# A change to a kernel

A Trainium2 kernel in Tile. Each change is traced through the code before it is run; then its result is given, and at the end why.

## The inputs

From the reference program:

~~~python
D_MODEL = 1024
BATCH = 1
SEQ = 512
DEPTH = 1
HEAD_DIM = 64
ROPE_THETA = 10000.0
NORM_EPS = 1e-6
NEG_INF = -1e30
DIFF_HEADS = 4
DIFF_V_DIM = 2 * HEAD_DIM
DIFF_WIDTH = DIFF_HEADS * DIFF_V_DIM
Q_BLOCK = 128
NSA_HEADS = 8
NSA_KV_GROUPS = 2
NSA_HEADS_PER_GROUP = NSA_HEADS // NSA_KV_GROUPS
NSA_WIDTH = NSA_HEADS * HEAD_DIM
KV_COLS = NSA_KV_GROUPS * HEAD_DIM
CMP_BLOCK = 32
CMP_STRIDE = 16
CMP_HIDDEN = 4 * HEAD_DIM
SLC_BLOCK = 64
SLC_TOPK = 16
WINDOW = 512
NSA_Q_BLOCK = 64
N_BRANCHES = 3
MIX_WIDTH = DIFF_WIDTH + NSA_WIDTH
IN_COLS = 2 * DIFF_HEADS * 2 * HEAD_DIM + DIFF_WIDTH + NSA_WIDTH + 6 * KV_COLS + NSA_HEADS * N_BRANCHES
D_FF = ((8 * D_MODEL + 3 * 256 - 1) // (3 * 256)) * 256
kernel_name = 'hybrid_diffattn_nsa_block'
_drawn_inputs = setup_inputs
def setup_inputs(seed: int = 0) -> dict:
    key = jax.random.key(seed)
    k = jax.random.split(key, 24)
    L = DEPTH
    def nrm(kk, shape, scale):
        return jax.random.normal(kk, shape, jnp.float32) * scale
    def gain(kk, n):
        return 1.0 + 0.05 * jax.random.normal(kk, (L, n), jnp.float32)
    cmp_in = CMP_BLOCK * HEAD_DIM
    return {
        'x': nrm(k[0], (BATCH, SEQ, D_MODEL), 1.0),
        'attn_pre_norm': gain(k[1], D_MODEL),
        'w_in': nrm(k[2], (L, D_MODEL, IN_COLS), D_MODEL ** -0.5),
        'lambda_q1': nrm(k[3], (L, HEAD_DIM), 0.1),
        'lambda_k1': nrm(k[4], (L, HEAD_DIM), 0.1),
        'lambda_q2': nrm(k[5], (L, HEAD_DIM), 0.1),
        'lambda_k2': nrm(k[6], (L, HEAD_DIM), 0.1),
        'diff_subln': gain(k[7], DIFF_V_DIM),
        'k_cmp_pos': nrm(k[8], (L, CMP_BLOCK, HEAD_DIM), 0.1),
        'k_cmp_w1': nrm(k[9], (L, cmp_in, CMP_HIDDEN), cmp_in ** -0.5),
        'k_cmp_w2': nrm(k[10], (L, CMP_HIDDEN, HEAD_DIM), CMP_HIDDEN ** -0.5),
        'v_cmp_pos': nrm(k[11], (L, CMP_BLOCK, HEAD_DIM), 0.1),
        'v_cmp_w1': nrm(k[12], (L, cmp_in, CMP_HIDDEN), cmp_in ** -0.5),
        'v_cmp_w2': nrm(k[13], (L, CMP_HIDDEN, HEAD_DIM), CMP_HIDDEN ** -0.5),
        'w_out': nrm(k[14], (L, MIX_WIDTH, D_MODEL), MIX_WIDTH ** -0.5),
        'attn_post_norm': gain(k[15], D_MODEL),
        'ffn_pre_norm': gain(k[16], D_MODEL),
        'w_gate': nrm(k[17], (L, D_MODEL, D_FF), D_MODEL ** -0.5),
        'w_up': nrm(k[18], (L, D_MODEL, D_FF), D_MODEL ** -0.5),
        'w_down': nrm(k[19], (L, D_FF, D_MODEL), D_FF ** -0.5),
        'ffn_post_norm': gain(k[20], D_MODEL),
    }
def setup_inputs(seed=0):
    import zlib
    import numpy as np
    out = dict(_drawn_inputs(seed))
    spreads = {}
    factors = {'lambda_q2': 200.0, 'k_cmp_pos': 22.89, 'lambda_q1': 3.63}
    for name, (base, spread) in spreads.items():
        noise = np.random.default_rng([zlib.crc32(name.encode()), seed]).standard_normal(out[name].shape)
        drawn = base * np.exp(spread * noise) if base else spread * noise
        out[name] = jnp.asarray(drawn.astype(out[name].dtype))
    for name, factor in factors.items():
        out[name] = (out[name] * factor).astype(out[name].dtype)
    return out
~~~

## The kernel

This version passes the check below. Parts that the changes do not touch are left out, as marked.

~~~python
from contextlib import ExitStack
import numpy as np
import concourse.bass as bass
import concourse.tile as tile
from concourse import mybir
from concourse._compat import with_exitstack
F32 = mybir.dt.float32
F32R = mybir.dt.float32r
BF16 = mybir.dt.bfloat16
AF = mybir.ActivationFunctionType
OP = mybir.AluOpType
AX = mybir.AxisListType
PSUM = bass.MemoryType.PSUM
P = 128
D_MODEL = 1024
SEQ = 512
NT = SEQ // P
NK = D_MODEL // P
HEAD_DIM = 64
HALF = HEAD_DIM // 2
ROPE_THETA = 10000.0
EPS = 1e-6
NEG_INF = -1e30
BIG = 3.0e38
DIFF_HEADS = 4
NSA_HEADS = 8
GROUPS = 2
HPG = NSA_HEADS // GROUPS
CMP_BLOCK = 32
CMP_STRIDE = 16
NCMP = (SEQ - CMP_BLOCK) // CMP_STRIDE + 1
NPAD = 32
CMP_HIDDEN = 4 * HEAD_DIM
NLH = CMP_BLOCK // 2
D_FF = ((8 * D_MODEL + 3 * 256 - 1) // (3 * 256)) * 256
NF = D_FF // P
LAM_INIT = 0.8 - 0.6 * float(np.exp(0.0))
NVG = 4 * HEAD_DIM + 3 * NSA_HEADS
DQ0, DK0, KCVC, DQ1, DK1, NQ0, KSKW, NQ1 = range(8)
SCALE = HEAD_DIM ** -0.5
WARM = 20
WARMX = 3
FIRST_PAIR = {"C": KCVC, "q0": DQ0, "k0": DK0, "n0": NQ0, "s": KSKW, "q1": DQ1, "k1": DK1, "n1": NQ1}
ORDER = (
    "C v1 q1 q0 k1 cv n1 W0 k0 n0 ck s v0 g W4 D0 D1 W1 N0 N1 N2 N3 W5 N4 W2 W3 N5 D2 M0 N6 W6 W7 M1 M2 M3 D3 F0 F1 N7"
)
HP = 400
POOL_LO = "157"
PSB = {"mm": 2, "sc": 3, "tr": 2, "av": 1}
MIX_A = (0, 1, 4, 5)
MIX_B = (2, 3, 6, 7)
NSC = "appp"
DSC = "pdpp"
RSB = "av"
CMPT = "mm"
BUFS = {"q": 2, "k": 4, "pt": 2, "c": 2, "o": 3}
LAST = 3
RAHEAD = 3
HOFF, HSLOTS = 8, 3
PRE, PAIRS = 4, 7
AHEAD, PRELEAD = 3, (2, 4, 5, 6, 7, 8, 9, 10, 11)
YPOS, YN = 3, 1
PB = 4
USE_W = "4"
HP2 = 1
NS = 36
WB = (3, 3, 3)
NB = {"big": 8, "ru": 2, "t21": 2}
HP3 = 60
PREE = "adad"
TRH = ("tr", "gu", "tr", "tr")
HIF = ()
HIT = ()
HIQ = ()
OTH = "a"
OTL = "p"
HIS = "d"
# ... lines 78 to 83 left out
):
    nc = tc.nc
    act, dve, pool, pe = nc.scalar, nc.vector, nc.gpsimd, nc.tensor
    def f32(ap):
        return ap.bitcast(F32)
    cpool = ctx.enter_context(tc.tile_pool(name="const", bufs=1))
    wpool = ctx.enter_context(tc.tile_pool(name="weights", bufs=3))
    dram = ctx.enter_context(tc.tile_pool(name="scratch", bufs=1, space=bass.MemoryType.DRAM))
    def load_w(src, w=1024):
        raw = wpool.tile([P, 1024], F32, tag="raw", name="wraw", bufs=WB[0])
        nc.sync.dma_start(raw[:, :w], src)
        return raw
    def to_r(eng, dst, src):
        if eng == "a":
            act.activation(dst, src, AF.Copy)
        else:
            dve.tensor_copy(dst, src)
    def split_slots():
        return [wpool.tile([P, 1024], F32R, tag=t, name="w" + t, bufs=b) for t, b in (("hi", WB[1]), ("lo", WB[2]))]
    def split_w(raw, w=1024, lo_eng=None, hi_eng="a"):
        hi, lo = split_slots()
        to_r(hi_eng, hi[:, :w], raw[:, :w])
        (lo_eng or dve).tensor_tensor(lo[:, :w], raw[:, :w], f32(hi[:, :w]), OP.subtract)
        return hi, lo
    eps = cpool.tile([P, 1], F32, name="eps")
    dve.memset(eps, EPS)
    last_exp = [None]
    def rsqrt_mean(outp, ss, scale, tag="h"):
        n = ss.shape[-1]
        v, y, t = (cpool.tile([P, n], F32, tag=f"rr{j}{tag}", name="rr", bufs=2) for j in range(3))
        act.activation(y, ss, AF.Ln, bias=eps, scale=scale)
        last_exp[0] = act.activation(y, y, AF.Exp, scale=-0.5)
        dve.tensor_scalar(v, ss, scale, EPS, OP.mult, OP.add)
        if n == 1:
            dve.scalar_tensor_tensor(t, y, y, v, OP.mult, OP.mult)
# ... lines 119 to 123 left out
    S = ctx.enter_context(tc.tile_pool(name="s", bufs=NS, side="left"))
    pad = ctx.enter_context(tc.tile_pool(name="pad", bufs=1, side="left"))
    pad.tile([P, 8], F32, name="pad")
    R = ctx.enter_context(tc.tile_pool(name="r", bufs=2, side="left"))
    tctx = ExitStack()
    T = tctx.enter_context(tc.tile_pool(name="t", bufs=2, side="right"))
    ident = cpool.tile([P, P], F32, name="ident")
    ident_r = T.tile([P, P], F32R, bufs=1, name="ident_r")
    ident_b = T.tile([P, P], BF16, bufs=1, name="ident_b")
    mask_b = T.tile([P, SEQ], BF16, bufs=1, name="mask_b")
    cmask_b = T.tile([P, NT * NPAD], BF16, bufs=1, name="cmask_b")
    sel = T.tile([P, 2 * NPAD], F32, bufs=1, name="sel")
    valid = T.tile([P, 1], F32, bufs=1, name="valid")
    ones = cpool.tile([P, 1], F32, name="ones")
    gc = cpool.tile([P, NK + 1], F32, name="gc")
    rstd = T.tile([P, NT], F32, bufs=1, name="rstd")
    nrstd = T.tile([P, NT], F32, bufs=1, name="nrstd")
    lam = T.tile([P, 1], F32, bufs=1, name="lam")
    gates = T.tile([P, NT, 3 * NSA_HEADS], F32, bufs=1, name="gates")
    kch = T.tile([P, GROUPS, NPAD], F32R, bufs=1, name="kch")
    kcl = T.tile([P, GROUPS, NPAD], F32R, bufs=1, name="kcl")
    vcs = T.tile([P, GROUPS, HEAD_DIM], F32R, bufs=1, name="vcs")
    psctx = ExitStack()
    PS = psctx.enter_context(tc.tile_pool(name="ps", bufs=2, space=PSUM))
    def sslot(name, dt=F32R):
        return S.tile([P, SEQ], dt, tag="s", name=name)
    TAGS = {"o": BUFS["o"], "c": BUFS["c"], "op": 1}
    def tslot(name, dt=F32, tag="c"):
        return T.tile([P, SEQ], dt, tag=tag, name=name, bufs=TAGS[tag])
    def ps(tag, name, dt=F32):
        return PS.tile([P, SEQ], dt, tag=tag, name=name, bufs=PSB[tag])
    act.preload_act_table_set("natural_log_exp_and_others")
    nc.sync.dma_start(gc, gcol)
    xh, xl = [], []
    raws = {}
    sqs = [None, None]
    def warm(n):
        for j in range(n):
            pe.matmul(warm_ps, warm_b[:, :P], warm_b, start=True, stop=True)
# ... lines 163 to 166 left out
    def rope_tile():
        return R.tile([P, 4, SEQ], F32R, tag="rope", name="rope")
    xraws = [None] * (NK // 2)
    def load_x(k):
        if k % 2 == 0:
            xraws[k // 2] = T.tile([P, 2, SEQ], F32R, tag="k", name="xraw", bufs=BUFS["k"])
        t = f32(xraws[k // 2][:, k % 2])
        nc.sync.dma_start(t, xT[:, k])
        h = sslot(f"xh{k}")
        act.activation(h, t, AF.Copy, scale=gc[:, k:k + 1])
        xh.append(h)
        if 0 < k < 4:
            for _ in range(WARMX):
                pe.matmul(warm_ps, h[:, :P], h, start=True, stop=True)
    def low_x(k):
        t = f32(xraws[k // 2][:, k % 2])
        l = sslot(f"xl{k}")
        dve.scalar_tensor_tensor(l, t, gc[:, k:k + 1], f32(xh[k]), OP.mult, OP.subtract)
        xl.append(l)
    def load_fm(m, split=False):
        raws[m] = load_w(wf[m])
        if split:
            raws[m] = split_w(raws[m])
# ... lines 190 to 206 left out
    cst = tslot("cst", tag="o")
    nc.sync.dma_start(cst, consts)
    dve.tensor_copy(ident, cst[:, 0:P])
    dve.tensor_copy(ident_r, cst[:, 0:P])
# ... lines 211 to 220 left out
    zero = T.tile([P, GROUPS], F32, bufs=1, name="zero")
# ... lines 222 to 224 left out
    for j in range(4):
        nc.sync.dma_start(rp[j], rope[:, j])
    ssum = ps("tr", "ssum")
    for i in range(NT):
        for j in range(2):
            pe.matmul(ssum[:, i:i + 1], sqs[j][:, i * P:(i + 1) * P], ones, start=(j == 0), stop=(j == 1))
    ssum = ssum[:, :NT]
    rsqrt_mean(rstd, ssum, 1.0 / D_MODEL)
    dve.tensor_scalar_mul(nrstd, rstd, -1.0)
    rb = ps("tr", "rb")
# ... lines 235 to 239 left out
    lv = sslot("lv", F32)
    nc.sync.dma_start(lv[:, :4 * HEAD_DIM], lamv.partition_broadcast(P))
    l2 = T.tile([P, 2], F32, bufs=1, name="l2")
    for j in range(2):
# ... lines 244 to 249 left out
    def fm_tile(m):
        hi, lo = raws.pop(m)
        pt = ps("mm", f"fm{m}")
        seq = [(hi, xh), (lo, xh), (hi, xl)]
        n = 0
        for w, xx in seq:
            for k in range(NK):
                pe.matmul(pt, w[:, k * P:(k + 1) * P], xx[k], start=(n == 0), stop=(n == 3 * NK - 1))
                n += 1
        return pt
    def rope_pair(pair, scale, c=None, s=None):
        c = cos if c is None else c
        s = sin if s is None else s
        wide = rope_tile()
        t2, t1, b, a = (f32(wide[:, j]) for j in range(4))
        for half, outs in enumerate((((t1, c), (a, s)), ((t2, s), (b, c)))):
            m = 2 * pair + half
            if m not in raws:
                load_fm(m, True)
            pt = fm_tile(m)
# ... lines 270 to 276 left out
    def qk_pair(pair, scale):
# ... lines 278 to 280 left out
        d = dram.tile([4, HALF, 4, SEQ], F32, name=f"qk{pair}")
# ... lines 282 to 286 left out
        dve.tensor_tensor(lo2, a, f32(hi2), OP.subtract)
        nc.sync.dma_start(d.rearrange("m d c t -> (m d) c t"), f32(wide))
        return d
    def load_q(d, m):
        q = T.tile([P, SEQ], F32R, tag="q", name="qst", bufs=BUFS["q"])
        nc.sync.dma_start(f32(q), d[m].rearrange("d c t -> (d c) t"))
        return q
    def load_k(d, m):
        kk = T.tile([P, 2, SEQ], F32R, tag="k", name="kst", bufs=BUFS["k"])
        src = d[m].rearrange("d (c h) t -> (d c) (h t)", h=2)
        dst = f32(kk).rearrange("(x r) h t -> r x (h t)", r=2)
        for r in range(2):
            nc.sync.dma_start(dst[r], src)
        return kk
    def cmp_pair():
        _, a, b, t1, t2 = rope_pair(KCVC, 1.0, ckv, skv)
        de = f32(rope_tile())[:, :2].rearrange("p x (y n) -> p x y n", y=2)
        dve.tensor_tensor(de[:, :, 0].rearrange("p r n -> p n r"), t1.rearrange("p (n r) -> p n r", r=2),
                          t2.rearrange("p (n r) -> p n r", r=2), OP.subtract)
        dve.tensor_tensor(de[:, :, 1].rearrange("p r n -> p n r"), a.rearrange("p (n r) -> p n r", r=2),
                          b.rearrange("p (n r) -> p n r", r=2), OP.add)
        d = dram.tile([2, GROUPS, HALF, 2, 2, SEQ // 2], F32, name="kcvc")
        nc.sync.dma_start(d.rearrange("v g d r c n -> (v g d) r c n"), de)
        return d
    def hie(tok):
        return "d" if tok in HIT else "a"
    def dv_half(c2):
        ws, res = [], []
        for c in range(2):
            raw = load_w(wdv[c2][:, 1024 * c:1024 * (c + 1)])
            ws.append(split_w(raw, hi_eng=hie(f"v{c2}")))
        for i in range(NT):
            pt = ps("mm", f"dv{i}")[:, :256]
# ... lines 320 to 331 left out
    def vg_proj():
# ... lines 333 to 354 left out
        g0 = gates[:, 0].rearrange("p (h b) -> p h b", b=3)[:, :, 0]
        dve.tensor_scalar(g0, g0, valid, None, OP.mult)
        return res
    def compress(d, v, w1, w2, posd, w2cols):
        xx = tslot("cx", tag="c")
        nc.sync.dma_start(xx.rearrange("p (g n) -> p g n", g=GROUPS), d[v].rearrange("g d r c n -> (d r c) g n"))
        pos = T.tile([P, NLH], F32, tag="pos", name="pos", bufs=2)
        nc.sync.dma_start(pos, posd.rearrange("(a d) l -> d a l", d=HALF))
        w2t = T.tile([P, 2, w2cols], F32, name=f"w2_{v}", bufs=1)
        if v:
            nc.sync.dma_start(w2t, w2)
        else:
            w2r = tslot("w2r", tag="c")[:, :2 * P].rearrange("p (j n) -> p j n", j=2)
            nc.sync.dma_start(w2r, w2)
            for j in range(2):
                act.activation(w2t[:, j].rearrange("p (d c r) -> p d c r", c=2, r=2),
# ... lines 371 to 374 left out
        for half in range(2):
            st = T.tile([P, 2, SEQ], F32R, tag="k", name="cst", bufs=BUFS["k"])
# ... lines 377 to 415 left out
        else:
# ... lines 417 to 419 left out
            for j in range(2):
                for g in range(GROUPS):
                    src = (slice(None), j, slice(g * NPAD, g * NPAD + NCMP))
                    bc = [P, 4, NCMP]
                    dve.tensor_tensor(hv[:, j, g, :, :NCMP], ptv[src].unsqueeze(1).to_broadcast(bc),
# ... lines 425 to 435 left out
    BASE = [0, 4, 7, 9]
    def softmax_map(q, kk, l):
        ptiles = []
        for grp in ((0, 1), (2,), (3,)):
            st = ps("sc", "sc")
            off = 0
            for i in grp:
# ... lines 443 to 448 left out
                nm = T.tile([P, 1], F32, tag="nm", name="nm", bufs=8)
                pt = T.tile([P, w], F32, tag=f"p{i}", name="p", bufs=PB)
# ... lines 451 to 454 left out
    def transpose_p(pts, pth, ptl):
        for js in ((0,), (1,), (2, 3)):
            tr = ps("tr", "tr")
            n = 0
            for j in js:
                for i in range(j, NT):
                    pe.transpose(tr[:, n * P:(n + 1) * P], pts[i][:, j * P:(j + 1) * P], ident)
                    n += 1
            sl = slice(BASE[js[0]], BASE[js[0]] + n)
            trv = tr[:, :n * P].rearrange("p (j q) -> p j q", q=P)
            act.activation(pth[:, sl], trv, AF.Copy)
            dve.tensor_tensor(ptl[:, sl], trv, f32(pth[:, sl]), OP.subtract)
    def row_mul(eng, p, l):
        if eng == "p":
            pool.tensor_tensor(p, p, l.to_broadcast(list(p.shape)), OP.mult)
        elif eng == "a":
            act.activation(p, p, AF.Copy, scale=l)
        else:
            dve.tensor_scalar(p, p, l, None, OP.mult)
    def new_pt():
        return [T.tile([P, 10, P], F32R, tag="pt" + n, name="pt" + n, bufs=BUFS["pt"]) for n in "hl"]
    def blocks(t, j):
        return t[:, BASE[j]:BASE[j] + NT - j].rearrange("p i q -> p (i q)")
    oth, otl = {}, {}
    def diff_head(*a):
        with tc.high_priority(offset=HP):
            diff_head_(*a)
    def nsa_head(*a):
        with tc.high_priority(offset=HP):
            nsa_head_(*a)
    def diff_head_(h, qd, kd, dv):
        l = T.tile([P, 2, NT], F32, tag="l", name="l", bufs=4)
# ... lines 487 to 491 left out
        dve.reciprocal(l, l)
        dve.tensor_scalar(l[:, 1], l[:, 1], lam, None, OP.mult)
        pth, ptl = new_pt()
        for i in range(NT):
# ... lines 496 to 513 left out
        rs = cpool.tile([P, NT], F32, tag="rs", name="rs", bufs=2)
# ... lines 515 to 523 left out
    def cmp_head(h, q, l):
# ... lines 525 to 532 left out
        nm = T.tile([P, NT], F32, tag="nmc", name="nmc", bufs=2)
        bc = [P, NT, NPAD]
        dve.tensor_reduce(nm, sv, AX.X, OP.max, negate=True)
        c = T.tile([P, P], F32, tag="pc", name="pc", bufs=2)
# ... lines 537 to 555 left out
    def nsa_head_(h, q, kst, vn, opair):
        g = h // HPG
        l = T.tile([P, 3, NT], F32, tag="l3", name="l3", bufs=4)
        def row_scale(b):
            dve.reciprocal(l[:, b], l[:, b])
            dve.tensor_tensor(l[:, b], l[:, b], gates[:, :, 3 * h + b], OP.mult)
# ... lines 562 to 593 left out
    def nsa(h, ksw, vn):
        if h % HPG == 0:
            kst[:] = [load_k(ksw, 2 * br + h // HPG) for br in range(2)]
        if h % 2 == 0:
            opair[0] = tslot("opair", tag="op")
        nsa_head(h, load_q(nq[h // HPG], h % HPG), kst, vn, opair[0])
    def load_wo(k, use_w=False, lo_eng=pool):
        raw = load_w(wo[k])
        if use_w:
            hi, lo = split_w(raw)
            wos[k] = [[t[:, c * SEQ:(c + 1) * SEQ] for c in range(2)] for t in (hi, lo)]
        else:
            wos[k] = split_s(raw, lo_eng)
    def split_s(raw, lo_eng):
        hl = [[sslot(f"ws{c}") for c in range(2)] for _ in range(2)]
        for c in range(2):
            to_r(HIS, hl[0][c], raw[:, c * SEQ:(c + 1) * SEQ])
            lo_eng.tensor_tensor(hl[1][c], raw[:, c * SEQ:(c + 1) * SEQ], f32(hl[0][c]), OP.subtract)
        return hl
    wos = [None] * NK
    mixp, mixw = [None] * (2 * NT), [None] * 2
    def mix_part(i, c):
        pt = ps("mm", "mixp")
        n = 0
        for k in MIX_A:
            for o, wi in ((oth, 0), (otl, 0), (oth, 1)):
                pe.matmul(pt, o[k][:, i * P:(i + 1) * P], wos[k][wi][c], start=(n == 0), stop=(n == 3 * len(MIX_A) - 1))
                n += 1
        if not i and not c:
            mixw[:] = [rope_tile() for _ in range(2)]
        mixp[2 * i + c] = f32(mixw[i // 2][:, 2 * (i % 2) + c])
        act.activation(mixp[2 * i + c], pt, AF.Copy)
    def mix_final(i, mix, kts, first, last):
        for c in range(2):
            n = 0
            for k in kts:
                for o, wi in ((oth, 0), (otl, 0), (oth, 1)):
                    pe.matmul(mix[c], o[k][:, i * P:(i + 1) * P], wos[k][wi][c],
                              start=(first and n == 0), stop=(last and n == 3 * len(kts) - 1))
                    n += 1
    kst, opair, nq = [], [None], [None, None]
    st = {}
    def step(tok):
# ... lines 637 to 667 left out
    def ff_weights(f, own=False):
        ws = []
        for w in (wg, wu):
            raw = load_w(w[f])
            ws.append(split_s(raw, dve) if own else split_w(raw))
        return ws
# ... lines 674 to 685 left out
    PO = ctx.enter_context(tc.tile_pool(name="po", bufs=1, space=PSUM, reuse_waits="tile"))
    A = ctx.enter_context(tc.tile_pool(name="a", bufs=1, side="right", reuse_waits="tile"))
    def big(name, dt=F32, tag="big"):
        return A.tile([P, D_MODEL], dt, tag=tag, name=name, bufs=NB[tag])
    def gain(j):
        t = big("gain", tag="ru")
        nc.sync.dma_start(t, grow[j].partition_broadcast(P))
        return t
    def wide(tag, name):
        return [PO.tile([P, SEQ], F32, tag=tag, name=name, bufs=4 if tag == "o" else 2) for _ in range(2)]
    g_post, g_pre = gain(0), gain(1)
    x2 = [big(f"x2_{i}") for i in range(NT)]
    for i in range(NT):
        nc.sync.dma_start(x2[i], x[i * P:(i + 1) * P])
    hth = A.tile([P, NK, SEQ], F32R, name="hth")
    htl = A.tile([P, NK, SEQ], F32R, name="htl")
    junk = {t: A.tile([P, SEQ], BF16, name="junk" + t, bufs=1) for t in "ab"}
    junk["c"] = junk["a"]
    def row_rsqrt(src, tag, also=None):
        ss = cpool.tile([P, 2], F32, tag="ss" + tag, name="ss", bufs=2)
        for c in range(2):
            act.activation(junk[tag], src[c], AF.Square, accum_out=ss[:, c:c + 1])
            if also and c == 0:
                also(c)
        dve.tensor_tensor(ss[:, 0:1], ss[:, 0:1], ss[:, 1:2], OP.add)
        r = cpool.tile([P, 1], F32, tag="rs" + tag, name="rs", bufs=2)
        rsqrt_mean(r, ss[:, 0:1], 1.0 / D_MODEL, tag)
        if also:
            also(1)
        return r
    CS = [slice(c * SEQ, (c + 1) * SEQ) for c in range(2)]
    HT = SEQ // 2
    def halves(t):
        return [t[:, sl] for sl in CS]
    mixt, us = [None] * NT, [None] * NT
    hraw = [None] * NT
    def norm_post(i, mix):
        mixt[i], us[i] = big("mixt"), big("u", tag="t21")
        m, u, x_ = halves(mixt[i]), halves(us[i]), halves(x2[i])
        for c in range(2):
            dve.tensor_tensor(m[c], mix[c], mixp[2 * i + c], OP.add)
            pool.tensor_tensor(u[c], m[c], g_post[:, CS[c]], OP.mult)
        r = row_rsqrt(m, "a")
        for c in range(2):
            dve.scalar_tensor_tensor(x_[c], u[c], r, x_[c], OP.mult, OP.add)
    scaled = [None]
    def norm_pre(i):
        u, x_ = halves(us[i]), halves(x2[i])
        m = halves(mixt[i])
        if PREE[i] == "a":
            for c in range(2):
                pool.tensor_tensor(u[c], x_[c], g_pre[:, CS[c]], OP.mult)
        r = row_rsqrt(x_, "b")
        for c in range(2):
            if PREE[i] == "a":
                act.activation(m[c], u[c], AF.Copy, scale=r)
            else:
                scaled[0] = dve.scalar_tensor_tensor(m[c], x_[c], r, g_pre[:, CS[c]], OP.mult, OP.mult)
        tr = wide(TRH[i], "trh")
        for c in range(2):
# ... lines 746 to 752 left out
        trs[i] = tr
    sums, raw4, trs = [], [None, None], [None] * NT
    def sum_alloc():
        for j in range(4):
            if j < 2:
                t = rope_tile().rearrange("p (s k) t -> p s (k t)", s=2)
                full = [t[:, s].rearrange("p (k t) -> p k t", t=HT) for s in range(2)]
            elif j == 2:
                full = [t[:, :4, HT:] for t in (hth, htl)]
            else:
                full = [big("hs", F32R).rearrange("p (k t) -> p k t", t=HT) for _ in range(2)]
            sums.append(([[t[:, k] for k in range(4)] for t in full], full))
    def h_sums_a(i):
        a21, a22 = trs[i + 2]
        hr = [f32(sslot("hr")) for _ in range(2)]
        for c in range(2):
            h_, l_ = (f32(t[:, 4 * c:4 * c + 4, i * P:(i + 1) * P]) for t in (hth, htl))
            dve.tensor_tensor(hr[c].rearrange("p (k t) -> p k t", t=P), h_, l_, OP.add)
        s1, s3 = (f32(sslot("s")) for _ in range(2))
        dve.tensor_tensor(s3, hr[0], a21, OP.subtract)
        act.activation(s1, a21, AF.Copy)
        dve.tensor_tensor(s1, s1, a22, OP.add)
        raw4[i] = hr, s1, s3
    def h_sums(i):
        hr, s1, s3 = raw4[i]
        s2, s4 = (f32(sslot("s")) for _ in range(2))
        dve.tensor_tensor(s2, s1, hr[0], OP.subtract)
        dve.tensor_tensor(s4, hr[1], s2, OP.subtract)
        raw4[i] = s3
        h_split(i, (0, s1), (1, s2), (3, s4))
    def h_split(i, *js):
        for j, s in js:
            h_, l_ = (t[:, :, i * P:(i + 1) * P] for t in sums[j][1])
            sv = s.rearrange("p (k t) -> p k t", t=P)
            act.activation(h_, sv, AF.Copy)
            dve.tensor_tensor(l_, sv, f32(h_), OP.subtract)
    ffr = [None] * NF
    def w_col(w, k):
        if isinstance(w, list):
            w, k = w[k // 4], k % 4
        return w[:, k * P:(k + 1) * P]
    def ff_gate(f, ws, s0, s1, tag):
        pts = wide(tag, "gu")
        for wi, w in enumerate(ws):
            pt = pts[wi][:, s0:s1]
            n = 0
            for ww, hx in ((w[0], hth), (w[0], htl), (w[1], hth)):
                for k in range(NK):
                    pe.matmul(pt, w_col(ww, k), hx[:, k, s0:s1],
                              start=(n == 0), stop=(n == 3 * NK - 1))
                    n += 1
        sl = ffr[f][:, s0:s1]
        with tc.issue_after(getattr(last_exp[0], "ins", last_exp[0])):
            act.activation(sl, pts[0][:, s0:s1], AF.Silu)
        dve.tensor_tensor(sl, sl, pts[1][:, s0:s1], OP.mult)
    def ht_block(t0, c):
        return [[t[:, 4 * c + k, t0:t0 + HT] for k in range(4)] for t in (hth, htl)]
    before = [None]
    def block_mul(pt, w, h, start=False):
        with ExitStack() as es:
            if before[0] is not None:
                es.enter_context(tc.issue_after(before[0]))
            n = 0
            for ww, hx in ((w[0], h[0]), (w[0], h[1]), (w[1], h[0])):
                for k in range(4):
                    m = pe.matmul(pt, ww[:, k * P:(k + 1) * P], hx[k], start=(start and n == 0),
                                  stop=(n == 11), skip_group_check=True)
                    n += 1
        before[0] = getattr(m, "ins", m)
    prep = {}
    def ff_prep(f):
        rg, ru, t21 = load_w(wg[f]), big("wu", tag="ru"), big("t21", tag="t21")
        nc.sync.dma_start(ru, wu[f])
        (b11, b21), (b12, b22) = halves(rg), halves(ru)
        (t2, t1), t3, t4 = halves(t21), b12, f32(sslot("t4"))
        ops = prep[f] = {}
        def operand(names, hl):
            for j, n in enumerate(names):
                ops[n] = [t[:, j * SEQ:(j + 1) * SEQ] for t in hl]
        def split(src, hi, lo):
            act.activation(hi, src, AF.Copy)
            dve.tensor_tensor(lo, src, f32(hi), OP.subtract)
            return hi, lo
        dve.tensor_tensor(t1, b12, b11, OP.subtract)
        dve.tensor_tensor(t2, b22, t1, OP.subtract)
        def home(odd):
            if f % 2 == odd:
                return split_slots()
            return big("wh", F32R), big("wl", F32R)
# ... lines 842 to 847 left out
    def ff_seven(f):
# ... lines 849 to 865 left out
        dve.tensor_tensor(cx, x, cx, OP.add)
        if late:
            late.pop()()
        def tail():
            for sl, c in ((lo, cy), (hi, cx)):
                last = act.activation(c[:, hi], c[:, hi], AF.Silu)
                dve.tensor_tensor(ffr[f][:, sl], c[:, lo], c[:, hi], OP.mult)
            if f == NF - 1:
                with tc.issue_after(getattr(last, "ins", last)):
                    act.preload_act_table_set("natural_log_exp_and_others")
        late.append(tail)
    late = []
    w0, w1 = st["F0"], st["F1"]
    for i in range(NT):
# ... lines 880 to 889 left out
    x2d = dram.tile([NT, P, D_MODEL], F32, name="x2d")
    for i in range(NT):
        nc.sync.dma_start(x2d[i], x2[i])
    sum_alloc()
    for f in range(2):
        ffr[f] = f32(sslot(f"ff{f}"))
    ff_gate(0, w0, 0, 256, "gu")
    ff_gate(1, w1, 0, 256, "o")
    with tc.issue_after(getattr(scaled[0], "ins", scaled[0])):
        for i in range(2):
            h_sums_a(i)
    ff_gate(0, w0, 256, SEQ, "o")
    ff_gate(1, w1, 256, SEQ, "gu")
    for i in range(2):
        h_sums(i)
    ffr[2] = f32(sslot("ff2"))
    w2 = ff_weights(2)
    ff_prep(3)
    ff_gate(2, w2, 0, SEQ, "o")
    for i in range(2):
        h_split(i, (2, raw4[i]))
    for f in range(3, NF):
        ffr[f] = f32(sslot(f"ff{f}"))
        if f < NF - 1:
            ff_prep(f + 1)
        ff_seven(f)
    late.pop()()
    L, H = slice(0, SEQ), slice(SEQ, D_MODEL)
    TL, TH = slice(0, HT), slice(HT, SEQ)
    queued = {}
    def q(eng, op, *a, **k):
        with ExitStack() as es:
            if eng in queued:
                es.enter_context(tc.issue_after(queued[eng]))
            r = getattr({"a": act, "d": dve}[eng], op)(*a, **k)
        r = r[-1] if isinstance(r, tuple) else r
        queued[eng] = getattr(r, "ins", r)
    def two(o, x, y, op=OP.subtract):
        q("d", "tensor_tensor", o, x, y, op)
    def pair(p):
        return PRE + 2 * p, PRE + 2 * p + 1
    raw, ops, nraw = {}, {}, [0]
    def next_raw():
        nraw[0] += 1
        if nraw[0] % 5 in (1, 3):
            return big("dr", tag="ru")
        return wpool.tile([P, D_MODEL], F32, tag="raw", name="dr", bufs=WB[0])
    def d_load(s):
        k, p = s
        t = next_raw()
        nc.sync.dma_start(t, wd[p if k == "d" else pair(p)[0]])
        raw[s] = t
        if k == "x":
            b21 = f32(sslot("b21"))
            nc.sync.dma_start(b21, wd[pair(p)[1]][:, L])
            raw[s] = t, b21
        elif k == "y":
            q1 = big("q1")
            nc.sync.dma_start(q1, wd[pair(p)[1]])
            raw[s] = t, q1
    def d_sums(s):
        k, p = s
        if k == "d":
            return
        a0, a1 = (ffr[f] for f in pair(p))
        if k == "x":
            r, b21 = raw[s]
            s1 = f32(sslot("s1"))[:, :HT]
            two(r[:, H], r[:, L], r[:, H])
            two(s1, a0[:, TH], a1[:, TH], OP.add)
            raw[s] = r, b21, s1
            return
        q0, q1 = raw[s]
        two(q0[:, H], q1[:, H], q0[:, H])
        two(a0[:, TH], a0[:, TL], a0[:, TH])
        two(q0[:, L], q0[:, L], q0[:, H], OP.add)
        two(a0[:, TL], a1[:, TH], a0[:, TH])
        two(q1[:, L], q1[:, L], q0[:, L])
        two(a1[:, TL], a1[:, TL], a0[:, TL])
    def h_slots(j):
        return [t.rearrange("p k t -> p (k t)")[:, HOFF + j * D_MODEL:HOFF + (j + 1) * D_MODEL] for t in (hth, htl)]
    def d_split(s):
        k, p = s
        if k == "d":
            if 0 < p < PRE:
                w = h_slots(p % HSLOTS)
            else:
                w = split_slots() if p < NF - 1 else (big("wh", F32R), big("wl", F32R))
            h = sslot("ffh"), sslot("ffl")
            parts = [(w, raw.pop(s), 1.0), (h, ffr[p], 1.0)]
            ops[s] = w, h
        elif k == "x":
            r, b21, s1 = raw.pop(s)
            a0, a1 = (ffr[f] for f in pair(p))
            w, b, a = split_slots(), (sslot("b21h"), sslot("b21l")), (big("ah", F32R), big("al", F32R))
            aj = [[t[:, j * HT:(j + 1) * HT] for t in a] for j in range(3)]
            parts = [(aj[0], a0[:, TL], 1.0), (w, r, 1.0), (aj[2], s1, -1.0), (aj[1], a1[:, TL], 1.0), (b, b21, 1.0)]
            ops[s] = aj, w, b
        else:
            q0, q1 = raw.pop(s)
            a0, a1 = (ffr[f] for f in pair(p))
            w0, w1 = (split_slots() if j >= HSLOTS else h_slots(j) for j in ((2 * p) % (HSLOTS + 3), (2 * p + 1) % (HSLOTS + 3)))
            h0, h1 = ((sslot("ah"), sslot("al")) for _ in range(2))
            parts = [(h0, a0, 1.0), (w0, q0, 1.0), (h1, a1, 1.0), (w1, q1, 1.0)]
            ops[s] = w0, w1, h0, h1
        for (hi, lo), src, sg in parts:
            q("a", "activation", hi, src, AF.Copy, scale=sg)
        for (hi, lo), src, sg in parts:
            if sg > 0:
                two(lo, src, f32(hi))
            else:
                q("d", "scalar_tensor_tensor", lo, src, sg, f32(hi), OP.mult, OP.subtract)
    def d_run(pt, a, b, start, stop):
        m = None
        for n, (x, y) in enumerate(((a[0], b[0]), (a[1], b[0]), (a[0], b[1]))):
            with tc.issue_after(before[0]):
                m = pe.matmul(pt, x, y, start=(start and n == 0), stop=(stop and n == 2), skip_group_check=True)
        before[0] = getattr(m, "ins", m)
    def d_block(pt, a, b, start, stop):
        for t in range(2):
            d_run(pt[t], [x[:, t * P:(t + 1) * P] for x in a], b, start, stop)
    dps = [big("dp", tag="t21"), big("dp", tag="t21")]
    pre = [("d", f) for f in range(PRE)]
    xs, ys = ([(k, p) for p in range(PAIRS)] for k in "xy")
    last = [("d", f) for f in range(PRE + 2 * PAIRS, NF)]
    steps, plan = pre + xs + ys + last, pre + xs[:YPOS] + ys[:YN] + xs[YPOS:] + ys[YN:] + last
    done = {"load": 0, "sums": 0, "split": 0}
    todo = {"load": d_load, "sums": d_sums, "split": d_split}
    def until(what, n):
        while done[what] < min(n, len(steps)):
            todo[what](plan[done[what]])
            done[what] += 1
    def ready(n):
        for j in range(done["split"], 1 + (n + 2 if n >= len(PRELEAD) else PRELEAD[n])):
            until("load", j + AHEAD)
            until("sums", j + 2)
            until("split", j + 1)
    ca, cb, cc, cd = (wide(t, "acc") for t in ("tr", "o", "gu", "o"))
    result = [[ca, cb], [cc, cd]]
    def d_plain(s, banks, first, end, order=((0, 0), (0, 1), (1, 0), (1, 1))):
        w, h = ops[s]
        for r, c in order:
            for t in range(2):
                i = 2 * r + t
                d_run(banks[r][c][t], [x[:, i * P:(i + 1) * P] for x in h], [x[:, CS[c]] for x in w],
                      first and (first is True or (r, c) in first), end)
    parts = [f32(rope_tile()) for _ in range(2)]
    c11, p5, u2, u3 = ([parts[j // 2][:, 2 * (j % 2) + t] for t in range(2)] for j in range(4))
    for n, s in enumerate(steps):
        ready(n)
        k, p = s
        if n < PRE:
            d_plain(s, [[cc, ca], [cb, cd]], n == 0, n == PRE - 1, ((0, 1), (1, 0), (1, 1), (0, 0)))
            if n == PRE - 1:
                d12, d21 = (halves(t) for t in dps)
                for d, src in ((d12, ca), (d21, cb)):
                    for t in range(2):
                        act.activation(d[t], src[t], AF.Copy)
        elif k == "x":
            (a11, a12, s1), w, b21 = ops.pop(s)
            first, end = p == 0, p == PAIRS - 1
            d_block(ca, a11, [t[:, L] for t in w], first, end)
            d_block(cb, s1, [t[:, H] for t in w], first, end)
            d_block(cc, a12, b21, False, end)
            if end:
                for src, o in ((cb, p5), (ca, c11)):
                    for t in range(2):
                        act.activation(o[t], src[t], AF.Copy)
                for src, o in ((cd, p5), (cc, c11)):
                    for t in range(2):
                        dve.tensor_tensor(o[t], src[t], o[t], OP.add)
        elif k == "y":
            w0, w1, h0, h1 = ops.pop(s)
            first, end = p == 0, p == PAIRS - 1
            def mul(pt, h, ts, w, cs, start):
                d_block(pt, [t[:, ts] for t in h], [t[:, cs] for t in w], start and first, end)
            mul(ca, h0, TL, w0, L, False)
            mul(cd, h0, TH, w0, H, True)
            mul(cb, h1, TL, w1, H, False)
            mul(cc, h1, TH, w1, L, True)
            if end:
                for t in range(2):
                    act.activation(u2[t], ca[t], AF.Copy)
                for t in range(2):
                    dve.tensor_tensor(u3[t], cd[t], u2[t], OP.add)
                for t in range(2):
                    dve.tensor_tensor(p5[t], u3[t], p5[t], OP.add)
                for o, d in ((u2, d12), (u3, d21)):
                    for t in range(2):
                        pool.dma_start(o[t], d[t], accum_op=OP.add)
        elif n < len(steps) - LAST:
            d_plain(s, result, s == last[0] and ((0, 0), (1, 1)), False, ((0, 1), (1, 0), (1, 1), (0, 0)))
    bases = [[c11, u2], [u3, p5]]
    g_ffn = gain(2)
    for i in range(NT):
        x2[i] = big("x2")
        nc.sync.dma_start(x2[i], x2d[i])
    queued.clear()
    banks = [(1, 1, 0), (0, 0, 0), (0, 1, 0), (0, 0, 1), (0, 1, 1), (1, 0, 0), (1, 1, 1), (1, 0, 1)]
    rows = [None] * NT
    gs = [[None] * 2 for _ in range(NT)]
    seen = [0] * NT
    def add_base(r, c, t):
        q("d", "tensor_tensor", result[r][c][t], result[r][c][t], bases[r][c][t], OP.add)
    for b in banks[:RAHEAD]:
        add_base(*b)
    for n, (r, c, t) in enumerate(banks):
        i, bank = 2 * r + t, result[r][c][t]
        for s in last[-LAST:]:
            w, h = ops[s]
            d_run(bank, [x[:, i * P:(i + 1) * P] for x in h], [x[:, CS[c]] for x in w], False, s == last[-1])
        if n + RAHEAD < len(banks):
            add_base(*banks[n + RAHEAD])
        if rows[i] is None:
            rows[i] = cpool.tile([P, 8], F32, tag="rrc", name="rr", bufs=2)
        m, v, y, e, f, _, s0, s1 = (rows[i][:, j:j + 1] for j in range(8))
        gs[i][c] = f32(sslot("ug"))
        q("a", "activation", junk["c"], bank, AF.Square, accum_out=s1 if seen[i] else s0)
        q("d", "scalar_tensor_tensor", gs[i][c], bank, -1.0, g_ffn[:, CS[c]], OP.mult, OP.mult)
        if not seen[i]:
            seen[i] = 1
            q("d", "tensor_scalar", m, s0, 4.0 / D_MODEL, 4.0 * EPS, OP.mult, OP.add)
            continue
        q("a", "activation", y, s1, AF.Ln, bias=m, scale=4.0 / D_MODEL)
        q("a", "activation", y, y, AF.Exp, scale=-0.5)
        q("d", "tensor_scalar", v, s1, 4.0 / D_MODEL, m, OP.mult, OP.add)
        q("d", "tensor_scalar", e, y, y, v, OP.mult, OP.mult)
        q("d", "tensor_scalar", f, e, -3.0, y, OP.add, OP.mult)
        for c2 in range(2):
            q("d", "scalar_tensor_tensor", gs[i][c2], gs[i][c2], f, halves(x2[i])[c2], OP.mult, OP.add)
            nc.sync.dma_start(out[i * P:(i + 1) * P, CS[c2]], gs[i][c2])
def _rope_tables():
    inv = (1.0 / (np.float32(ROPE_THETA) ** (np.arange(0, HEAD_DIM, 2, dtype=np.float32) / np.float32(HEAD_DIM))))
    ang = np.arange(SEQ, dtype=np.float32)[:, None] * inv.astype(np.float32)[None, :]
    tab = np.stack([np.cos(ang), np.sin(ang)]).astype(np.float32)
    tab = np.tile(tab.transpose(0, 2, 1), (2, P // HALF, 1))
    tab[2, P // 2:], tab[3, P // 2:] = 1.0, 0.0
    return np.ascontiguousarray(tab.transpose(1, 0, 2))
def _consts():
    c = np.zeros((P, SEQ), np.float32)
    r = np.arange(P)
    c[:, :P] = np.eye(P)
    c[:, P:2 * P] = np.where(r[None, :] > r[:, None], NEG_INF, 0.0)
    n = np.arange(NPAD)
    for i in range(NT):
        q = i * P + r
        bad = (CMP_STRIDE * n[None, :] + CMP_BLOCK - 1 > q[:, None]) | (n[None, :] >= NCMP)
        c[:, 2 * P + i * NPAD:2 * P + (i + 1) * NPAD] = np.where(bad, NEG_INF, 0.0)
    n2 = 2 * NCMP
    c[:2 * n2, 3 * P:3 * P + n2] = np.tile(np.eye(n2), (2, 1))
    c[:, 3 * P + n2] = r >= CMP_BLOCK - 1
    return c
def _layout(inp):
    a = {k: np.asarray(v) for k, v in inp.items()}
    x = a["x"][0]
    w = a["w_in"][0]
    res = {}
    res["xT"] = x.T.reshape(NK, P, SEQ).transpose(1, 0, 2)
    res["x"] = x
    off = np.cumsum([0, 512, 512, 512, 512, 128, 128, 128, 128, 128, 128])
    dq, dk, dvo, nqo, kc, vc, ks, vs, kw, vw, gt = [int(o) for o in off]
    H = HEAD_DIM
    bases = [
        [dq + H * m for m in range(4)], [dk + H * m for m in range(4)],
        [kc, kc + H, vc, vc + H],
        [dq + H * m for m in range(4, 8)], [dk + H * m for m in range(4, 8)],
        [nqo + H * m for m in range(4)], [ks, ks + H, kw, kw + H],
        [nqo + H * m for m in range(4, 8)],
    ]
    def kt(m):
        return m.reshape(NK, P, -1).transpose(1, 0, 2)
    tiles = []
    for b in bases:
        for half in range(2):
            cols = np.concatenate([np.arange(HALF) + s + HALF * half for s in b])
            tiles.append(kt(w[:, cols]).reshape(P, -1))
    res["wf"] = np.stack(tiles)
    res["wdv"] = np.stack([kt(w[:, dvo + 256 * c:dvo + 256 * (c + 1)]).reshape(P, -1) for c in range(2)])
    vcols = np.concatenate([np.arange(vs, vs + 128), np.arange(vw, vw + 128), np.arange(gt, gt + 24)])
    res["wvg"] = kt(w[:, vcols])
    res["wo"] = a["w_out"][0].reshape(NK, P, D_MODEL)
    for n, k in (("wg", "w_gate"), ("wu", "w_up")):
        res[n] = a[k][0].reshape(NK, P, D_FF // P, P).transpose(2, 1, 0, 3).reshape(-1, P, NK * P)
    res["wd"] = a["w_down"][0].reshape(-1, P, D_MODEL)
    for n, k in (("kw1", "k_cmp_w1"), ("vw1", "v_cmp_w1")):
        res[n] = a[k][0].reshape(NLH, P, CMP_HIDDEN).transpose(1, 0, 2)
    kw2 = a["k_cmp_w2"][0].reshape(2, P, H).transpose(1, 0, 2)
    res["kw2"] = np.concatenate([kw2, kw2], axis=2)
    res["vw2"] = a["v_cmp_w2"][0].reshape(2, P, H).transpose(1, 0, 2)
    res["kpos"] = a["k_cmp_pos"][0].reshape(NLH, P).T
    res["vpos"] = a["v_cmp_pos"][0].reshape(NLH, P).T
    res["gcol"] = np.concatenate([a["attn_pre_norm"][0].reshape(NK, P).T, a["diff_subln"][0][:, None]], axis=1)
    res["grow"] = np.stack([a["attn_post_norm"][0], a["ffn_pre_norm"][0], a["ffn_post_norm"][0]])
    res["lamv"] = np.concatenate([a[f"lambda_{n}"][0] for n in ("q1", "k1", "q2", "k2")])
    res["rope"] = _rope_tables()
    res["consts"] = _consts()
    return {k: np.ascontiguousarray(v) for k, v in res.items()}
def kernel(**inputs):
    import concourse.bacc as _bacc
    from concourse.bass_utils import run_bass_kernel_spmd as _run
    nc = _bacc.Bacc("TRN2", target_bir_lowering=False, num_devices=1)
    arrays, args = {}, []
    for name, a in _layout(inputs).items():
        arrays[f"in_{name}"] = a
        args.append(nc.dram_tensor(f"in_{name}", a.shape, mybir.dt.from_np(a.dtype), kind="ExternalInput").ap())
    o = nc.dram_tensor("out_0", (SEQ, D_MODEL), F32, kind="ExternalOutput").ap()
    with tile.TileContext(nc, schedule_with_timeline_sim=True) as tc:
        hybrid_block_kernel(tc, *args, o)
    r = _run(nc, [arrays], core_ids=[0])
    return r.results[0]["out_0"].reshape(1, SEQ, D_MODEL)
~~~

## The check

Each version is built for the chip and then run in the instruction-level simulator with its race detector on. The run must end, and the outputs must be finite and agree with the reference within bounds. A version can fail by a data race, a semaphore race, a deadlock, NaN or inf, wrong values, a read of memory that it has not written, or a refusal by the build. The simulator fills memory that was never written with NaN and refuses most reads of bytes that still belong to an earlier tile. Tile gives a tile its slot at its first write; tiles of one tag take their slots in the order in which the code first writes them, while other ready work may be reordered; a deadlock over slots is found when the kernel is built.

## Change 1, to the kernel above

~~~diff
--- before.py
+++ after.py
@@ -1091,6 +1091,11 @@
     seen = [0] * NT
     def add_base(r, c, t):
         q("d", "tensor_tensor", result[r][c][t], result[r][c][t], bases[r][c][t], OP.add)
+    def finish(i, f):
+        for c in range(2):
+            q("d", "scalar_tensor_tensor", gs[i][c], gs[i][c], f, halves(x2[i])[c], OP.mult, OP.add)
+            nc.sync.dma_start(out[i * P:(i + 1) * P, CS[c]], gs[i][c])
+    late = None
     for b in banks[:RAHEAD]:
         add_base(*b)
     for n, (r, c, t) in enumerate(banks):
@@ -1101,23 +1106,26 @@
         if n + RAHEAD < len(banks):
             add_base(*banks[n + RAHEAD])
         if rows[i] is None:
-            rows[i] = cpool.tile([P, 8], F32, tag="rrc", name="rr", bufs=2)
+            rows[i] = cpool.tile([P, 8], F32, tag="rrc", name="rr", bufs=3)
         m, v, y, e, f, _, s0, s1 = (rows[i][:, j:j + 1] for j in range(8))
         gs[i][c] = f32(sslot("ug"))
         q("a", "activation", junk["c"], bank, AF.Square, accum_out=s1 if seen[i] else s0)
         q("d", "scalar_tensor_tensor", gs[i][c], bank, -1.0, g_ffn[:, CS[c]], OP.mult, OP.mult)
         if not seen[i]:
+            q("d", "tensor_scalar", m, s0, 4.0 / D_MODEL, 4.0 * EPS, OP.mult, OP.add)
+        if late:
+            finish(*late)
+            late = None
+        if not seen[i]:
             seen[i] = 1
-            q("d", "tensor_scalar", m, s0, 4.0 / D_MODEL, 4.0 * EPS, OP.mult, OP.add)
             continue
         q("a", "activation", y, s1, AF.Ln, bias=m, scale=4.0 / D_MODEL)
         q("a", "activation", y, y, AF.Exp, scale=-0.5)
         q("d", "tensor_scalar", v, s1, 4.0 / D_MODEL, m, OP.mult, OP.add)
         q("d", "tensor_scalar", e, y, y, v, OP.mult, OP.mult)
         q("d", "tensor_scalar", f, e, -3.0, y, OP.add, OP.mult)
-        for c2 in range(2):
-            q("d", "scalar_tensor_tensor", gs[i][c2], gs[i][c2], f, halves(x2[i])[c2], OP.mult, OP.add)
-            nc.sync.dma_start(out[i * P:(i + 1) * P, CS[c2]], gs[i][c2])
+        late = i, f
+    finish(*late)
 def _rope_tables():
     inv = (1.0 / (np.float32(ROPE_THETA) ** (np.arange(0, HEAD_DIM, 2, dtype=np.float32) / np.float32(HEAD_DIM))))
     ang = np.arange(SEQ, dtype=np.float32)[:, None] * inv.astype(np.float32)[None, :]
~~~

### Trace

1. The diff, hunk by hunk.
 - Hunk 1 adds `finish(i, f)`, which holds the two closing `scalar_tensor_tensor` operations and the two output DMAs of a row tile. It also adds `late = None`. It touches `gs`, `x2`, `out` and the name `late`.
 - Hunk 2 raises tag `rrc` in `cpool` from 2 to 3 buffers.
 - Hunk 2 places the `m` computation before a call of `finish(*late)`, with `seen[i] = 1` and `continue` after it.
 - Hunk 2 replaces the inline closing loop by `late = i, f` and adds one `finish(*late)` after the loop. PSUM banks, shapes and `d_run` calls do not change.

2. The loop by hand, with i = 2r + t.
 - n=0, (1,1,0): i=2, first visit, `late` None. Square into s0, scaling into `gs[2][1]`, `m`, continue.
 - n=1, (0,0,0): i=0, first visit.
 - n=2, (0,1,0): i=0, second visit, `late = 0, f`.
 - n=3, (0,0,1): i=1, first visit; `m` of i=1, then finish(0), `late` None, continue.
 - n=4, (0,1,1): i=1, second visit, `late = 1, f`.
 - n=5, (1,0,0): i=2, second visit; finish(1), then Ln, Exp, v, e, f of i=2, `late = 2, f`.
 - n=6, (1,1,1): i=3, first visit; `m`, finish(2), continue.
 - n=7, (1,0,1): i=3, second visit, `late = 3, f`; after the loop finish(3).
 Each i is finished once, so all eight 128-by-512 pieces of `out` are written. `late` is never None at the final call.

3. Does the name `late` collide? Earlier in the same function `late = []` serves `ff_seven`, which does `late.append(tail)` and `late.pop()()`. A closure sees the rebinding. The last `ff_seven(f)` call is in `for f in range(3, NF)`, and the last `late.pop()()` stands right after that loop, far above `late = None`. Nothing printed after it calls `ff_seven`. The test `if late:` sees None or a tuple of two items, so no access pattern is tested for truth. Closed by the position of `late.pop()()`.

4. Does `finish` receive the right `f`? The line `m, v, y, e, f, _, s0, s1 = ...` rebinds `f` on every trip. At n=3 it names the f column of i=1, while `late` was bound at n=2 to the column of i=0. The parameter `f` of `finish` shadows the outer name, and its `c` is local too, so the outer loop's `c` survives. The values are those the removed lines used.

5. Who writes what `finish` reads? Both `gs[i][0]` and `gs[i][1]` are filled by `q("d", "scalar_tensor_tensor", gs[i][c], bank, -1.0, ...)` on the two visits of i, both earlier than its `finish`. The f column is written by `q("d", "tensor_scalar", f, e, -3.0, y, ...)` one trip before. `x2[i]` is loaded by DMA from `x2d` before the loop. All are Tile tiles, so Tile supplies the waits, including the one from the in-place update to the output DMA. The Trainium skill says that program order on the Vector engine does not make a read after write safe; here the dependency on f is tracked by the tile, not left to the queue. Operands are the same as before: SBUF tensors with a [P, 1] scalar.

6. Slots of `rrc`, the place where a longer life could block. First writes come in the order i=2 (n=0), i=0 (n=1), i=1 (n=3), i=3 (n=6), each by the Square's `accum_out`. With three slots, i=2, 0 and 1 take one each without a wait. At n=6 the Square of i=3 needs a free slot. Last readers: i=0 in finish(0) at n=3, i=1 in finish(1) at n=5, i=2 in finish(2) at n=6, after the `m` of i=3.

7. Question: could i=3 be made to wait for the slot of i=2? Then Square(n=6) would wait for finish(2), which is queued on the Vector engine behind the `m` of i=3, which reads the s0 of that same Square: a cycle. That needs strict rotation of slots. Tile takes slots from a pool of free ones. The unchanged order confirms it: with two slots, rotation would give i=1 at n=3 the slot of i=2, whose readers at n=5 stand behind the n=3 Square in the ScalarE chain of `q`, and that version would not have built. So i=3 takes the slot of i=0 or i=1. Those releases depend on Vector operations at n=3 or n=5, which need only the Exp at n=2 or n=4, all queued before the n=6 Square. No cycle.

8. Had the buffer count stayed 2, i=1's Square at n=3 would have needed finish(0), queued behind the `m` of i=1. The third slot removes exactly that: live at n=3 are i=2, 0 and 1, three tiles.

9. Slots of tag `s`. `gs` tiles now live one trip longer. The last four "d" steps hold at most 4 × 2 `ffh`/`ffl`, and `ug` at most 8: 16 of NS = 36. Earlier tenants (`ffr`, splits) have their last readers before the tail. No `big` or `ru` tile is allocated after `x2` and `g_ffn`, so holding `x2[i]` longer blocks nobody.

10. Engine neighbours. At n=5 the Vector chain is: base add if any (n+3=8, none), scaling of `gs[2][0]`, finish(1), v, e, f. v waits on nothing from finish(1). The ScalarE Ln of i=2 needs `m` from n=0 and s1 from its Square. `queued["d"]` is always an earlier instruction, so issue edges point backwards only. Base adds stay before `finish` in each trip, and the matmuls of bank n+3 wait only for them.

11. Space, tail phase, in bytes per partition.
 - weights 9 × 4096 = 36864; S 36 × 2048 = 73728; R 2 × 8192 = 16384; pad 32.
 - A: big 8 × 4096 = 32768, ru and t21 16384, hth and htl 32768, junk 2048: 83968.
 - cpool, printed tiles rounded to 32: eps 32, ones 32, gc 64, ident 512, nine `rr` tags × 2 × 32 = 576, rs 64, ss 128, rsa and rsb 128, rrc now 96: 1632.
 The sum is 212608, against the skill's roughly 208 KiB usable on trn2, about 212,800: about 200 bytes spare. The added slot costs 32. Left-out lines could place more in `cpool`; they are not guessed at, and the growth is one minimal slot.

12. Numbers and PSUM. The formulas for m, v, e and f are identical, and so is the final multiply-add, only later for i=0, 1 and 2. Banks are read by the same operations as before, and `finish` touches no PSUM. The riskiest new access is the Square of i=3 into a reused `rrc` slot; `bufs=3` with finish(0) at n=3 closes it. The remaining doubt is the thin space margin. Forecast: it passes.

Verdict before the run: it passes the check (chance of passing: 92 in 100).

### Result

The version passed the check.

## Why change 1 passed

A near version deadlocked:

~~~text
DeadlockException: Deadlock detected!
Tile rr_7490 (needed by I-7492, InstActivation from kernel.py::924) is waiting for a slot of tag 'rrc' of pool 'const' (bufs=2); all of that tag's slots are held by rr_7442, rr_7457.
If the tiles on a line above must be live at the same time, raise bufs= for their tag or give some of them another tag.
  line 1204, in kernel: with tile.TileContext(nc, schedule_with_timeline_sim=True) as tc:
~~~

From that version to this one:

~~~diff
--- before.py
+++ after.py
@@ -1107,5 +1107,5 @@
             add_base(*banks[n + RAHEAD])
         if rows[i] is None:
-            rows[i] = cpool.tile([P, 8], F32, tag="rrc", name="rr", bufs=2)
+            rows[i] = cpool.tile([P, 8], F32, tag="rrc", name="rr", bufs=3)
         m, v, y, e, f, _, s0, s1 = (rows[i][:, j:j + 1] for j in range(8))
         gs[i][c] = f32(sslot("ug"))
~~~

The change lengthens the life of the `rrc` tiles of i=0, 1 and 2. Their `finish(i, f)` now reads the f column one trip later, and for i=0 and i=2 that is after the next row's `m`.

Row tiles are first written for i=2 (n=0), i=0 (n=1), i=1 (n=3) and i=3 (n=6). At n=3 the first two are still live: i=2 has its second visit at n=5, and i=0 waits for `finish(0)`, which `q` orders behind the `m` of i=1. That `m` reads the s0 written by the Square which needs the third slot.

With `bufs=2` this is a cycle. The near version's message says so: `rr_7490`, needed by an activation, waits while `rr_7442` and `rr_7457` hold all of `rrc`. These are likely the tiles of i=1, i=2 and i=0; the message does not give the row numbers. The only differing line is `bufs=2` against `bufs=3`.

At n=6 the tiles of i=0 and i=1 have had their last readers queued (n=3 and n=5), so i=3 finds a slot without waiting for `finish(2)`.

The kernel before the change could live with two slots because its closing loop ran within trip n=2, ahead of the n=3 Square. The deciding rule, that a tile waits while every slot of its tag is held, comes from the message.

On a chip. No chip run of this version is shown, and a pass in the simulator leaves that open.

The trace in hindsight. The forecast was right. Step 8 decided it: it named the very cycle that two buffers give at n=3, and step 7 settled n=6.

Step 7 is false in "which need only the Exp at n=2 or n=4": `finish(0)` also stands behind the `m` of i=1, which needs the n=3 Square, and both need their x2 loads. All of these precede the n=6 Square, so its conclusion stands.

Step 10 is false in "wait only for them": each matmul of `d_run` is also issued after `before[0]`. Steps 5 and 9 are too broad in "one trip before" and "live one trip longer": for i=3, f is written at n=7 and `finish(3)` comes next, so nothing is deferred.

The space sum of step 11 recounts to 212608 bytes, but left-out lines could add to `cpool`; the pass settles that it fits. It also bears out what step 7 drew from the two-slot kernel that passed, that slots are not taken in strict rotation.

To carry over. When a change defers the last read of a tagged tile past the next tile's first use on an ordered queue, count the tiles of that tag live at each first write and compare with `bufs`, tracing whether the release is queued behind an instruction that needs the new slot.
